# A change to a kernel

A Trainium2 kernel in Tile. Each change is traced through the code before it is run; then its result is given, and at the end why.

## The inputs

From the reference program:

~~~python
D_MODEL = 1024
BATCH = 1
SEQ = 1024
DEPTH = 2
HEAD_DIM = 64
NSA_HEADS = 8
NSA_KV_HEADS = 2
CMP_LEN = 32
CMP_STRIDE = 16
SEL_LEN = 64
SEL_TOPK = 16
NSA_WINDOW = 512
SWA_HEADS = 8
SWA_KV_HEADS = 2
SWA_WINDOW = 128
Q_BLOCK = 128
MLSTM_HEADS = 4
MLSTM_QK_DIM = 128
MLSTM_V_DIM = 256
MLSTM_CHUNK = 64
CONV_WIDTH = 4
FFN_HIDDEN = -(-8 * D_MODEL // (3 * 256)) * 256
RMS_EPS = 1e-6
NEG_INF = -1e30
FORCE_SCORE = 1e9
NSA_REP = NSA_HEADS // NSA_KV_HEADS
SWA_REP = SWA_HEADS // SWA_KV_HEADS
AB_SPLITS = (NSA_HEADS * HEAD_DIM,) + (NSA_KV_HEADS * HEAD_DIM,) * 6 + (NSA_HEADS * 3, SWA_HEADS * HEAD_DIM, SWA_KV_HEADS * HEAD_DIM, SWA_KV_HEADS * HEAD_DIM)
AB_IN = sum(AB_SPLITS)
AB_MIX = (NSA_HEADS + SWA_HEADS) * HEAD_DIM
C_SPLITS = (2 * MLSTM_HEADS * MLSTM_QK_DIM, MLSTM_HEADS * MLSTM_V_DIM, MLSTM_HEADS * MLSTM_V_DIM, MLSTM_HEADS, MLSTM_HEADS)
C_IN = sum(C_SPLITS)
C_MIX = MLSTM_HEADS * MLSTM_V_DIM
kernel_name = 'nsa_swasink_mlstm_hybrid'
~~~

The reference program's inputs, by name, type and shape:

~~~text
x: float32 [1, 1024, 1024]
norm_mix: float32 [2, 1024]
norm_ffn: float32 [2, 1024]
ffn_w_gate: float32 [2, 1024, 2816]
ffn_w_up: float32 [2, 1024, 2816]
ffn_w_down: float32 [2, 2816, 1024]
ab_w_in: float32 [1, 1024, 2072]
ab_gate_bias: float32 [1, 24]
nsa_pos_k: float32 [1, 32, 64]
nsa_pos_v: float32 [1, 32, 64]
nsa_cmp_k_w1: float32 [1, 2048, 64]
nsa_cmp_k_w2: float32 [1, 64, 64]
nsa_cmp_v_w1: float32 [1, 2048, 64]
nsa_cmp_v_w2: float32 [1, 64, 64]
swa_sinks: float32 [1, 8]
ab_w_out: float32 [1, 1024, 1024]
c_w_in: float32 [1, 1024, 3080]
c_conv_w: float32 [1, 4, 1024]
c_conv_b: float32 [1, 1024]
c_igate_bias: float32 [1, 4]
c_fgate_bias: float32 [1, 4]
c_w_out: float32 [1, 1024, 1024]
final_norm: float32 [1024]
~~~

## The kernel

This version passes the check below. Parts that the changes do not touch are left out, as marked.

~~~python
import numpy as np
import concourse.bass as bass
import concourse.tile as tile
from concourse import mybir
from concourse.masks import make_identity
from itertools import chain
F32 = mybir.dt.float32
F32R = mybir.dt.float32r
AF = mybir.ActivationFunctionType
OP = mybir.AluOpType
AX = mybir.AxisListType
PSUM = bass.MemoryType.PSUM
D, T, P, H5 = 1024, 1024, 128, 512
NC = D // P
FFN = 2816
NEG = -1e30
EPS = 1e-6
ORDER = (3, 2, 1, 0)
PAGES = {"x": 16, "h": 16, "k": 20, "w": 12, "q": 8}
PAGE = 520
OX = (("k", "k"), ("k", "q"), ("k", "x"), ("k", "x"))
class Net:
    def __init__(self, tc, a, out):
        self.tc, self.nc, self.a, self.out = tc, tc.nc, a, out
        self.attn = False
    def page(self, tag, name, dt=F32, w=H5):
        n = PAGES[tag]
        t = self.pg.tile([P, 2 * PAGE if tag == "x" else PAGE], dt, name=name, tag=tag, bufs=n)
        return t[:, :w]
    def pair(self, tag, name):
        if tag == "x":
            t = self.page("x", name, F32R, w=2 * H5)
            return t[:, :H5], t[:, H5:]
        return self.page(tag, name, F32R), self.page(tag, name, F32R)
    def acc(self, name="acc"):
        if self.attn == "sinks":
            return self.ps.tile([P, H5], F32, name=name, tag="pb", bufs=3)
        if self.attn:
            return self.ps.tile([P, H5], F32, name=name, tag="pa", bufs=2)
        return self.ps.tile([P, H5], F32, name=name, tag="acc", bufs=3)
    def tmp_ps(self, name="tp"):
        if self.attn:
            return self.ps.tile([P, H5], F32, name=name, tag="T", bufs=2)
        return self.ps.tile([P, H5], F32, name=name, tag="tp", bufs=3)
    def setup(self, ctx):
        tc, nc = self.tc, self.nc
        self.cst = ctx.enter_context(tc.tile_pool(name="cst", bufs=1))
        self.wp = ctx.enter_context(tc.tile_pool(name="wp", bufs=2))
        self.pg = ctx.enter_context(tc.tile_pool(name="pg", bufs=1))
        self.sm = ctx.enter_context(tc.tile_pool(name="sm", bufs=4))
        self.ps = ctx.enter_context(tc.tile_pool(name="ps", bufs=4, space=PSUM))
        self.dr = ctx.enter_context(tc.tile_pool(name="dr", bufs=1, space=bass.MemoryType.DRAM))
    def consts(self):
        nc, a = self.nc, self.a
        self.ident = self.cst.tile([P, P], F32, name="ident")
        make_identity(nc, self.ident)
        self.identr = self.cst.tile([P, P], F32R, name="identr")
        nc.vector.tensor_copy(self.identr, self.ident)
        self.ones = self.cst.tile([P, P], F32, name="ones")
        nc.vector.memset(self.ones, 1.0)
        self.eps = self.cst.tile([P, 1], F32, name="eps")
# ... lines 62 to 64 left out
        rows = self.wp.tile([80, P], F32, name="vrows", tag="vrows", bufs=1)
        at = 0
# ... lines 67 to 73 left out
        self.vec = self.cst.tile([P, 80], F32, name="vec")
        nc.vector.tensor_copy(self.vec, p[:, :80])
    @staticmethod
    def flat(ap):
        n = 1
        for s in ap.shape:
            n *= s
        return bass.AP(tensor=ap.tensor, offset=ap.offset, ap=[[1, n]])
    def v(self, name, i):
        c = self.col[name] + i
        return self.vec[:, c:c + 1]
    def hi_copy(self, out, in_, eng="pool"):
        nc = self.nc
        if eng == "pool":
            nc.gpsimd.tensor_scalar(out, in_, 1.0, 0.0, op0=OP.mult, op1=OP.add)
        elif eng == "act":
            nc.scalar.copy(out, in_)
        else:
            nc.vector.tensor_copy(out, in_)
    def lo_sub(self, out, in_, hi):
        self.nc.vector.tensor_tensor(out, in_, hi.bitcast(F32), op=OP.subtract)
    def parts(self, x, tag, eng):
        hi, lo = self.pair(tag, "hi")
        self.hi_copy(hi, x, eng)
        self.lo_sub(lo, x, hi)
        return hi, lo
    def load_w(self, src, kc, width=256):
        nc = self.nc
        st = self.wp.tile([P, 8, 256], F32, name="ws", tag="ws")
        nc.sync.dma_start(st[:, :kc, :width], src.rearrange("(k p) n -> p k n", p=P))
        return [st[:, :kc, i:min(i + P, width)] for i in range(0, width, P)]
    def split_w(self, st, pool=False):
        nc = self.nc
        kc, n = st.shape[1], st.shape[2]
        w = self.wp.tile([P, 2, 8, P], F32R, name="whl", tag="whl")
        hi, lo = w[:, 0, :kc, :n], w[:, 1, :kc, :n]
        if pool:
            self.hi_copy(hi, st, "pool")
            nc.gpsimd.tensor_tensor(lo, st, hi.bitcast(F32), op=OP.subtract)
        else:
            self.w_i = getattr(self, "w_i", 0) + 1
            self.hi_copy(hi, st, "act" if self.w_i % 2 else "pool")
            self.lo_sub(lo, st, hi)
        return w
    def product(self, ps, w, xs, start=True, stop=True):
        nc = self.nc
        n = len(xs)
        for k, (xh, xl) in enumerate(xs):
            nc.tensor.matmul(ps, w[:, 0, k], xh, start=(start and k == 0), stop=False)
            nc.tensor.matmul(ps, w[:, 0, k], xl, start=False, stop=False)
            nc.tensor.matmul(ps, w[:, 1, k], xh, start=False, stop=(stop and k == n - 1))
    def product_steps(self, ps, w, xs):
        for k in range(0, len(xs), 2):
            for i in (k, k + 1):
                xh, xl = xs[i]
                self.nc.tensor.matmul(ps, w[:, 0, i], xh, start=i == 0, stop=False)
                self.nc.tensor.matmul(ps, w[:, 0, i], xl, start=False, stop=False)
                self.nc.tensor.matmul(ps, w[:, 1, i], xh, start=False, stop=i == len(xs) - 1)
            if k + 2 < len(xs):
                yield
    def load_narrow(self, cols, width):
        nc = self.nc
        st = self.wp.tile([P, 8, 256], F32, name="ws", tag="ws")
        nc.vector.memset(st[:, :, :width], 0.0)
        for src, c in cols:
            nc.sync.dma_start(st[:, :, c:c + src.shape[1]], src.rearrange("(k p) n -> p k n", p=P))
        w = self.wp.tile([P, 2, 8, P], F32R, name="whl", tag="whl")
        hi = w[:, 0, :, 0:width]
        self.hi_copy(hi, st[:, :, :width], "act")
        self.lo_sub(w[:, 0, :, width:2 * width], st[:, :, :width], hi)
        return w[:, 0, :, 0:2 * width]
    def narrow(self, w, hf, out, n, page):
        nc = self.nc
        width = w.shape[2] // 2
        ps = self.tmp_ps()
        for k, (xh, xl) in enumerate(self.xs[hf]):
            nc.tensor.matmul(ps[:2 * width], w[:, k], xh, start=k == 0, stop=False)
            nc.tensor.matmul(ps[:2 * width], w[:, k], xl, start=False, stop=k == NC - 1)
        rb = self.rb(hf)
        nc.vector.tensor_tensor(page, ps[width:width + n], rb[width:width + n], op=OP.mult)
        nc.vector.tensor_tensor(out, ps[:n], rb[:n], op=OP.mult)
        nc.vector.tensor_add(out, out, page)
    def norm_begin(self):
        self.xs = [[None] * NC for _ in range(2)]
        self.sq = [None, None]
    def rsqrt(self, out, ss):
        nc = self.nc
        nc.vector.tensor_scalar(ss, ss, 1.0 / D, EPS, op0=OP.mult, op1=OP.add)
        nc.scalar.activation(out, ss, AF.Ln)
        nc.scalar.activation(out, out, AF.Exp, scale=-0.5)
        nc.vector.tensor_mul(ss, ss, out)
        nc.vector.scalar_tensor_tensor(ss, ss, -0.5, out, op0=OP.mult, op1=OP.mult)
        nc.vector.scalar_tensor_tensor(out, ss, 1.5, out, op0=OP.add, op1=OP.mult)
    def norm_chunk(self, h, hf, c, gname, gi):
        self.norm_parts(h, hf, c, gname, gi)
        self.square(h, hf)
    def norm_parts(self, h, hf, c, gname, gi):
        nc = self.nc
        g = self.v(gname, gi * NC + c)
        xh, xl = self.pair("x", "xh")
        nc.gpsimd.tensor_scalar(xh, h, g, 0.0, op0=OP.mult, op1=OP.add)
        nc.vector.scalar_tensor_tensor(xl, h, g, xh.bitcast(F32), op0=OP.mult, op1=OP.subtract)
        self.xs[hf][c] = (xh, xl)
    def square(self, h, hf):
        nc = self.nc
        if self.sq[hf] is None:
            self.sq[hf] = self.cst.tile([P, H5], F32, name="sqa", tag=f"rb{hf}", bufs=1)
            nc.scalar.activation(self.sq[hf], h, AF.Square)
        else:
            t = self.page("w", "sqt")
            nc.scalar.activation(t, h, AF.Square)
            nc.vector.tensor_add(self.sq[hf], self.sq[hf], t)
    def norm_end(self):
        self.rbs = [None, None]
    def rb(self, hf):
        if self.rbs[hf] is None:
            nc = self.nc
            p = self.ps.tile([P, H5], F32, name="nrm", tag="ts", bufs=3)
            nc.tensor.matmul(p, self.ones, self.sq[hf], start=True, stop=True)
            m = self.page("w", "rm", w=H5)
            nc.vector.tensor_scalar(m, p, 1.0 / D, EPS, op0=OP.mult, op1=OP.add)
            r0 = self.page("w", "r0", w=H5)
            nc.scalar.activation(r0, m, AF.Ln)
            nc.scalar.activation(r0, r0, AF.Exp, scale=-0.5)
            nc.vector.tensor_mul(m, m, r0)
            nc.vector.scalar_tensor_tensor(m, m, -0.5, r0, op0=OP.mult, op1=OP.mult)
            rb = self.rbs[hf] = self.cst.tile([P, H5], F32, name="rb", tag=f"rb{hf}", bufs=1)
            nc.vector.scalar_tensor_tensor(rb, m, 1.5, r0, op0=OP.add, op1=OP.mult)
        return self.rbs[hf]
    def times_r(self, out, ps, hf, scale=1.0):
        nc = self.nc
        if scale == 1.0:
            nc.vector.tensor_tensor(out, ps, self.rb(hf), op=OP.mult)
        else:
            nc.vector.scalar_tensor_tensor(out, ps, scale, self.rb(hf), op0=OP.mult, op1=OP.mult)
    def loads(self):
        nc, a = self.nc, self.a
        x = a["x"].rearrange("b t d -> (b t) d")
        self.xt = {}
        def load(hf, i):
            for j in range(4):
                t = self.xt[hf, i, j] = self.page("k", "xt", w=H5)
                nc.sync.dma_start(t, x[hf * H5 + j * P:hf * H5 + (j + 1) * P, i * H5:(i + 1) * H5])
        load(0, 0)
        self.consts()
        st = self.wp.tile([P, 8, 256], F32, name="ws", tag="ws")
        self.w_first = [st[:, :, i * P:(i + 1) * P] for i in range(2)]
        for i in range(2):
            if i:
                load(0, 1)
            nc.sync.dma_start(self.w_first[i], a["ab_w_in"][0][:, 1816 + i * P:1944 + i * P].rearrange("(k p) n -> p k n", p=P))
        load(1, 0)
        load(1, 1)
    def begin(self):
        nc, xt = self.nc, self.xt
        self.spill = self.dr.tile([NC, P, T], F32, name="spill")
        self.xs = [[None] * NC for _ in range(2)]
        self.rbs = []
        for hf in range(2):
            ss = self.sm.tile([P, 4, 2], F32, name="ss", bufs=1)
            for c in range(NC):
                p = self.tmp_ps()
                for j in range(4):
                    nc.tensor.transpose(p[:, j * P:(j + 1) * P], xt[hf, c // 4, j][:, c % 4 * P:(c % 4 + 1) * P], self.ident)
                h = self.page("h", "h0")
                self.hi_copy(h, p, ("act", "act", "dve")[c % 3])
                nc.sync.dma_start(self.spill[c][:, hf * H5:(hf + 1) * H5], h)
                self.norm_parts(h, hf, c, "nm", 0)
            for j in range(4):
                for i in range(2):
                    nc.scalar.activation(self.page("w", "sqx", w=H5), xt[hf, i, j], AF.Square, accum_out=ss[:, j, i:i + 1])
            r = self.sm.tile([P, 2, 4], F32, name="r1", bufs=1)
            nc.vector.tensor_add(r[:, 0], ss[:, :, 0], ss[:, :, 1])
            self.rsqrt(r[:, 1], r[:, 0])
            dg = self.page("w", "dg", w=H5)
            nc.vector.tensor_tensor(dg.rearrange("p (j t) -> p j t", j=4), self.ident[:, None, :].to_broadcast([P, 4, P]),
                                    r[:, 1, :, None].to_broadcast([P, 4, P]), op=OP.mult)
            p = self.tmp_ps()
            nc.tensor.matmul(p, self.ones, dg, start=True, stop=True)
            rb = self.cst.tile([P, H5], F32, name="rb", tag=f"rb{hf}", bufs=1)
            nc.scalar.copy(rb, p)
            self.rbs.append(rb)
    def attn_consts(self):
        nc, a = self.nc, self.a
        mk = self.at.tile([P, 13, P], F32, name="mk")
        self.mks, self.mkw = mk[:, 0:8], mk[:, 8:13]
        nc.vector.memset(mk, 0.0)
        for m in (self.mks[:, 7], self.mkw[:, 4]):
            nc.gpsimd.affine_select(m, m, [[-1, P]], OP.is_ge, NEG, base=0, channel_multiplier=1)
        nc.gpsimd.affine_select(self.mkw[:, 0], self.mkw[:, 0], [[1, P]], OP.is_gt, NEG, base=0, channel_multiplier=-1)
        self.mkc = self.at.tile([P, 120], F32, name="mkc")
        nc.vector.memset(self.mkc, 0.0)
        nc.gpsimd.affine_select(self.mkc, self.mkc, [[-16, 120]], OP.is_ge, NEG, base=56 * 16 - 31, channel_multiplier=1)
        self.sink = self.at.tile([P, 2, 8], F32, name="sink")
        s = a["swa_sinks"]
        nc.sync.dma_start(self.sink[:, 0], bass.AP(tensor=s.tensor, offset=s.offset, ap=[[0, P], [1, 8]]))
        nc.vector.tensor_scalar(self.sink[:, 1], self.sink[:, 0], -1.0, None, op0=OP.mult)
        self.gbias = self.at.tile([24, 1], F32, name="gbias")
        nc.sync.dma_start(self.gbias, self.flat(a["ab_gate_bias"]).rearrange("(p o) -> p o", o=1))
        self.ig = self.at.tile([P, 8, 24], F32, name="ig")
    def build_k(self, kf, br, hf):
        nc = self.nc
        for g in range(2):
            k = self.page("h" if br < 2 else "k", "K", F32R)
            s, o = slice(64 * g, 64 * g + 64), slice(64 - 64 * g, 128 - 64 * g)
            self.hi_copy(k[s], kf[s], "act")
            self.lo_sub(k[o], kf[s], k[s])
            self.K[br, g, hf] = k
    def build_v(self, vf, br, hf):
        nc = self.nc
        p = self.tmp_ps()
        for j in range(4):
            nc.tensor.transpose(p[:, j * P:(j + 1) * P], vf[:, j * P:(j + 1) * P], self.ident)
        pv = p.rearrange("p (j g d) -> p j g d", j=4, g=2)
        for g in range(2):
            vt = self.page("h" if br < 2 else "k", "V", F32R)
            vv = vt.rearrange("p (j h d) -> p j h d", j=4, h=2)
            nc.scalar.copy(vv[:, :, 0], pv[:, :, g])
            nc.vector.tensor_tensor(vv[:, :, 1], pv[:, :, g], vv[:, :, 0].bitcast(F32), op=OP.subtract)
            self.V[br, g, hf] = vt
    def ab_in(self):
        nc, a = self.nc, self.a
        w_in = a["ab_w_in"][0]
        self.K, self.V = {}, {}
        self.qs = self.dr.tile([2, 2, H5, T], F32, name="qs")
        self.kvs = {}
        QA, KC, VC, KS, VS, KW, VW, G, QB, KB, VB = (0, 512, 640, 768, 896, 1024, 1152, 1280, 1304, 1816, 1944)
        def q_tile(kind, mt):
            def f(ps, hf):
                q = self.page("w", "qf")
                self.times_r(q, ps, hf, 0.125)
                qh, ql = self.parts(q, "w", "act")
                for i, t in enumerate((qh, ql)):
                    nc.sync.dma_start(self.qs[kind, i, mt * P:(mt + 1) * P, hf * H5:(hf + 1) * H5], t.bitcast(F32))
            return f
        def k_tile(br):
            def f(ps, hf):
                kf = self.page("w", "kf")
                self.times_r(kf, ps, hf)
                self.build_k(kf, br, hf)
            return f
        def v_tile(br):
            def f(ps, hf):
                vf = self.page("w", "vf")
                self.times_r(vf, ps, hf)
                self.build_v(vf, br, hf)
            return f
        def c_tile(kv):
            def f(ps, hf):
                if hf == 0:
                    self.kvs[kv] = self.at.tile([P, 1040], F32, name="kvs", bufs=1)
                for g in range(2):
                    s = slice(64 * g, 64 * g + 64)
                    for q in range(2):
                        nc.vector.tensor_tensor(self.kvs[kv][64 * q:64 * q + 64, g * H5 + hf * 256:g * H5 + (hf + 1) * 256],
                                                ps[s, q::2], self.rb(hf)[s, q::2], op=OP.mult)
                if hf:
                    self.compress(kv)
            return f
        def g_part():
            w = self.load_narrow([(w_in[:, G:G + 24], 0)], 32)
            for hf in range(2):
                z = self.page("w", "gz")[0:24]
                self.narrow(w, hf, z, 24, self.page("w", "gz2")[0:24])
                nc.vector.tensor_scalar(z, z, self.gbias, -1.0, op0=OP.add, op1=OP.mult)
                nc.vector.tensor_scalar(z, z, 88.0, None, op0=OP.min)
                nc.scalar.activation(z, z, AF.Exp)
                p = self.tmp_ps()
                for j in range(4):
                    nc.tensor.transpose(p[:, j * 24:j * 24 + 24], z[:, j * P:(j + 1) * P], self.ident[:24, :24])
                nc.vector.tensor_scalar(self.ig[:, hf * 4:hf * 4 + 4].rearrange("p a b -> p (a b)"), p[:, :96],
                                        1.0, None, op0=OP.add)
                yield
        def part(c0, fs):
            ws = self.w_first if c0 == KB else self.load_w(w_in[:, c0:c0 + 256], NC)
            order = [(0, 0), (1, 0), (0, 1), (1, 1)] if c0 == KB else [(0, 0), (0, 1), (1, 0), (1, 1)]
            sw = {}
            for i, hf in order:
                if i not in sw:
                    sw[i] = self.split_w(ws[i])
                ps = self.acc()
                yield from self.product_steps(ps, sw[i], self.xs[hf])
                fs[i](ps, hf)
                yield
        first = [(KB, [k_tile(2), v_tile(2)]), (QB, [q_tile(1, 0), q_tile(1, 1)]),
                 (QB + 256, [q_tile(1, 2), q_tile(1, 3)])]
        second = [(KC, [c_tile(0), c_tile(1)]), (KS, [k_tile(0), v_tile(0)]), (KW, [k_tile(1), v_tile(1)]),
                  (QA, [q_tile(0, 0), q_tile(0, 1)])]
        third = [(QA + 256, [q_tile(0, 2), q_tile(0, 3)])]
        first, second, third = [[part(*x) for x in xs] for xs in (first, second, third)]
        return chain(*first), chain(*second, g_part()), chain(*third)
    def log_sigmoid(self, out, z):
        nc = self.nc
        n = z.shape[0]
        t = self.page("w", "lst")[0:n, 0:z.shape[1]]
        nc.vector.scalar_tensor_tensor(t, z, -1.0, z, op0=OP.mult, op1=OP.min)
        nc.scalar.activation(t, t, AF.Exp)
        nc.scalar.activation(t, t, AF.Ln, bias=1.0)
        nc.vector.scalar_tensor_tensor(out, z, 0.0, t, op0=OP.min, op1=OP.subtract)
    def compress(self, kv):
        nc, a = self.nc, self.a
        nb = 63
        w1 = [self.page("k", "cw1", w=H5).rearrange("p (i e) -> p i e", e=64) for _ in range(2)]
        for i in range(2):
            nc.sync.dma_start(w1[i], a["nsa_cmp_k_w1" if kv == 0 else "nsa_cmp_v_w1"][0][1024 * i:1024 * i + 1024]
                              .rearrange("(i q) e -> q i e", q=P))
        w1 = [w1[i // 8][:, i % 8] for i in range(16)]
        w2 = self.at.tile([64, 64], F32, name="cw2", tag=f"cw2{kv}")
        nc.sync.dma_start(w2, a["nsa_cmp_k_w2" if kv == 0 else "nsa_cmp_v_w2"][0])
        pos = self.page("w", "pos")[0:16, 0:P]
        nc.sync.dma_start(pos, a["nsa_pos_k" if kv == 0 else "nsa_pos_v"][0].rearrange("(i q) d -> i (q d)", q=2))
        pp = self.tmp_ps()
        nc.tensor.transpose(pp[:, :16], pos, self.ident[:16, :16])
        kvs = self.kvs[kv]
        nc.vector.tensor_copy(kvs[:, 1024:1040], pp[:, :16])
        ps = self.tmp_ps()
        for i in range(16):
            nc.tensor.matmul(ps[:64, :129], w1[i], kvs[:, i:i + 1025:8], start=(i == 0), stop=(i == 15))
        bias = self.at.tile([64, 1], F32, name="cbias", tag=f"cbias{kv}")
        nc.vector.tensor_copy(bias, ps[:64, 128:129])
        s = self.page("w", "cs", w=P)[0:64]
        nc.scalar.activation(s, ps[:64, :P], AF.Silu, bias=bias)
        po = self.tmp_ps()
        if kv == 0:
            nc.tensor.matmul(po[:64, :P], w2, s, start=True, stop=True)
        for g in range(2):
            if kv == 0:
                c = slice(64 * g, 64 * g + nb)
                k = self.at.tile([P, 64], F32R, name=f"kc{g}")
                nc.vector.memset(k.bitcast(F32), 0.0)
                nc.scalar.copy(k[0:64, :nb], po[:64, c])
                nc.vector.tensor_tensor(k[64:128, :nb], po[:64, c], k[0:64, :nb].bitcast(F32), op=OP.subtract)
                self.Kc[g] = k
            else:
                c = slice(64 * g, 64 * g + 64)
                nc.tensor.matmul(po[:nb, c], s[:, 64 * g:64 * g + nb], w2, start=True, stop=True)
                vt = self.at.tile([P, P], F32R, name=f"vtc{g}")
                nc.vector.memset(vt.bitcast(F32), 0.0)
                nc.scalar.copy(vt[:nb, 0:64], po[:nb, c])
                nc.vector.tensor_tensor(vt[:nb, 64:128], po[:nb, c], vt[:nb, 0:64].bitcast(F32), op=OP.subtract)
                self.Vc[g] = vt
    def load_q(self, kind, g, n):
        nc = self.nc
        qa, qb = self.pair("q", "qa")
        for i, t in enumerate((qa, qb)):
            src = self.qs[kind, i, 256 * g:256 * g + 256, n * P:(n + 1) * P].rearrange("(r d) q -> d r q", d=64)
            for k in range(2):
                self.last_q = nc.sync.dma_start(t[64 * k:64 * k + 64].bitcast(F32).rearrange("d (r q) -> d r q", r=4), src)
        return qa, qb
    def key_parts(self, br, g, lo, hi):
        out, at = [], 0
        while lo <= hi:
            hf = lo // 4
            e = min(hi, hf * 4 + 3)
            out.append((self.K[br, g, hf][:, (lo % 4) * P:(e % 4 + 1) * P], at))
            at += (e - lo + 1) * P
            lo = e + 1
        return out
    def units(self, kind, g, n):
        def vals(br, first):
            return [self.V[br, g, j // 4][:, (j % 4) * P:(j % 4 + 1) * P] for j in range(first, n + 1)]
        mks, mkw = (m.rearrange("p a b -> p (a b)") for m in (self.mks, self.mkw))
        if kind == 0:
# ... lines 437 to 441 left out
        first = max(0, n - 1)
        w = (n + 1 - first) * P
        return [(3, self.key_parts(2, g, first, n), w, self.mkw[:, 0:5:4] if n else self.mkw[:, 4], vals(2, first))]
    def pinned(self, ins):
        return self.tc.keep_in_program_order(ins)
    def scores(self, q, unit, g, n):
        nc = self.nc
        br, parts, w, mask, _ = unit
        qa, qb = q
        st = self.sm.tile([P, 4, 4], F32, name="st", bufs=6)
        es = []
        two = br < 3 and n >= 4
        def tile():
            if two:
                return self.ps.tile([P, 2 * H5], F32, name="S", bufs=2)
            return self.ps.tile([P, H5], F32, name="S1", bufs=3)
        def products(p, at, r):
            for k, c in parts:
                for i, qq in enumerate((qa, qb)):
                    nc.tensor.matmul(p[:, at + c:at + c + k.shape[1]], qq[:, r * P:(r + 1) * P], k,
                                     start=i == 0, stop=i == 1, skip_group_check=True)
# ... lines 463 to 479 left out
        at = max(0, n - 4) * P if br == 2 and two else 0
# ... lines 481 to 510 left out
    def weights(self, unit, g, n, st, es):
# ... lines 512 to 525 left out
        for r in range(4):
            nc.gpsimd.tensor_scalar(es[r][:, :w], es[r][:, :w], f[:, r:r + 1], 0.0, op0=OP.mult, op1=OP.add)
    def values(self, unit, es, po, first, last):
        nc = self.nc
        br, _, w, _, vals = unit
        n = min(P, w)
        late = None
        def products(j, v, eh, el):
            self.pinned(nc.tensor.matmul(po, v[:n], eh[:n], start=first and j == 0, stop=False))
            self.pinned(nc.tensor.matmul(po, v[:n], el[:n], start=False, stop=last and j == len(vals) - 1))
# ... lines 536 to 549 left out
    def outputs(self, kind, g, n, po):
# ... lines 551 to 559 left out
        for i in range(2):
            nc.sync.dma_start(self.os[i, r0:r0 + 256, n * P:(n + 1) * P].rearrange("(r d) q -> d r q", d=64),
                              o[64 * i:64 * i + 64].bitcast(F32).rearrange("d (r q) -> d r q", r=4))
    def blocks(self, todo):
        work, pos = [], []
        for i, b in enumerate(todo):
            sizes = [1, b[2] + 1, min(b[2], 4) + 1] if b[0] == 0 else [min(b[2], 1) + 1]
            for k, size in enumerate(sizes):
                work.append((b, k, k == len(sizes) - 1))
                pos.append((i + sum(sizes[:k]) / sum(sizes), size / sum(sizes)))
        pos += [(len(todo) + i, 1) for i in range(2)]
        qs, done, late = {}, [], None
        def ahead(i):
            if i < len(todo):
                qs[todo[i]] = self.load_q(*todo[i])
        ahead(0)
        ahead(1)
        for i in range(len(work) + 2):
            tiles, sc = iter(()), iter(())
            per = 1
            if i > 1:
                b, k, last = work[i - 2]
                unit = done[i - 2][2]
                if k == 0:
                    po = self.acc("po")
                tiles = self.values(unit, done[i - 2][1], po, k == 0, last)
                per = -(-len(unit[4]) // 4)
            if i < len(work):
                b, j, _ = work[i]
                if j == 0:
                    ahead(todo.index(b) + 2)
                    us = self.units(*b)
                sc = self.scores(qs[b], us[j], b[1], b[2])
            if 0 < i <= len(work):
                st, es, u = done[i - 1]
                self.weights(u, work[i - 1][0][1], work[i - 1][0][2], st, es)
            res, end = None, None
            self.attn = "sinks" if pos[i][0] < 24 else "nsa"
            for r in range(5):
                res = next(sc, res)
                if r == 0 and late:
                    late()
                    late = None
                for k in range(per):
                    x = next(tiles, None)
                    if callable(x):
                        end = x
                    yield pos[i][0] + pos[i][1] * (r * per + k + 1) / (5 * per)
            for x in tiles:
                if callable(x):
                    end = x
            for res in sc:
                pass
            if i < len(work):
                done.append((*res, us[j]))
            if end:
                def late(end=end, args=work[i - 2][0], po=po, last=work[i - 2][2]):
                    end()
                    if last:
                        self.outputs(*args, po)
        late()
    def mixer_ab(self):
        nc, tc = self.nc, self.tc
        self.Kc, self.Vc = {}, {}
        self.attn = "sinks"
        with tc.tile_pool(name="at", bufs=1) as self.at:
            self.attn_consts()
            self.os = self.dr.tile([2, 1024, T], F32, name="os")
            first, second, third = self.ab_in()
            for _ in first:
                pass
            self.h = [[None] * NC for _ in range(2)]
            todo = [(1, g, n) for n in range(8) for g in range(2)]
            todo += [(0, 0, n) for n in range(4)] + [(0, 1, n) for n in range(4)]
            todo += [(0, g, n) for n in range(4, 8) for g in range(2)]
            def squares(steps):
                for done in steps:
                    if done:
                        if done[0] == 0:
                            self.norm_begin()
                        self.square(self.h[0][done[0]], 0)
                    yield
            beside = [(0.0, 0.0, 15.5, 74, second), (15.5, 15.5, 17.9, 16, third),
                      (18.0, 18.6, 26.4, 32, self.ab_out(range(4, 8), (0, 1))),
                      (26.9, 27.8, 31.0, 16, squares(self.ab_out(range(0, 4), (0,)))),
                      (31.8, 32.4, 33.9, 8, self.ab_out(range(0, 2), (1,)))]
            done = [0] * len(beside)
            for at in self.blocks(todo):
                for i, (load, start, end, steps, gen) in enumerate(beside):
                    want = max(steps * (at - start) / (end - start), at >= load)
                    while done[i] < want and next(gen, self) is not self:
                        done[i] += 1
            for _ in chain(*(x[4] for x in beside)):
                pass
            last = self.ab_out(range(2, 4), (1,))
            next(last)
            for c in range(NC):
                self.norm_parts(self.h[0][c], 0, c, "nf", 0)
            for step in last:
                if step:
                    self.norm_chunk(self.h[1][step[0]], 1, step[0], "nf", 0)
        self.attn = False
        self.norm_end()
    def ab_out(self, chunks, hfs):
        nc = self.nc
        w_out = self.a["ab_w_out"][0]
        c0, n = chunks[0], len(chunks)
        xs = {hf: [] for hf in hfs}
        for hf in hfs:
            for c in chunks:
                t = self.page("x", "oh", F32R, w=2 * H5)
                with self.behind():
                    nc.sync.dma_start(t.bitcast(F32).rearrange("p (i t) -> p i t", i=2),
                                      self.os[:, c * P:(c + 1) * P, hf * H5:(hf + 1) * H5].rearrange("i p t -> p i t"))
                xs[hf].append((t[:, :H5], t[:, H5:]))
        yield
        for c2 in range(4):
            ws = self.load_w(w_out[P * c0:P * (c0 + n), c2 * 256:(c2 + 1) * 256], n)
            for i in range(2):
                c = c2 * 2 + i
                w = self.split_w(ws[i])
                for hf in hfs:
                    if c0 == 4:
                        h = self.h[hf][c] = self.page("k", "h")
                        with self.behind():
                            nc.sync.dma_start(h, self.spill[c][:, hf * H5:(hf + 1) * H5])
                    h = self.h[hf][c]
                    ps = self.acc()
                    yield from self.product_steps(ps, w, xs[hf])
                    nc.vector.tensor_add(h, h, ps)
                    yield c, hf
    def behind(self):
        return self.tc.issue_after(self.last_q.ins)
    def mix_out(self, w_out, layer, xs):
        nc = self.nc
        self.norm_begin()
        self.h = [[None] * NC for _ in range(2)]
        for c2 in range(4):
            ws = self.load_w(w_out[:, c2 * 256:(c2 + 1) * 256], NC)
            for i, w in enumerate(ws):
                c = c2 * 2 + i
                w = self.split_w(w)
                for hf in range(2):
                    h = self.page("h", "h")
                    nc.sync.dma_start(h, self.spill[c][:, hf * H5:(hf + 1) * H5])
                    ps = self.acc()
                    self.product(ps, w, xs[hf])
                    nc.vector.tensor_add(h, h, ps)
                    self.h[hf][c] = h
                    self.norm_chunk(h, hf, c, "nf", layer)
        self.norm_end()
    def ffn(self, layer, last):
        nc, a = self.nc, self.a
        wg, wu, wd = (a[f"ffn_w_{n}"][layer] for n in ("gate", "up", "down"))
        xs = self.xs
        self.hg = {}
        groups = [(i, min(i + 4, 22)) for i in range(0, 22, 4)] if last else [(max(i, 0), i + 4) for i in range(-2, 22, 4)]
        for c0, c1 in groups:
            hid = {}
            for m in range(c0, c1, 2):
                wgs = self.load_w(wg[:, m * P:(m + 2) * P], NC)
                wus = self.load_w(wu[:, m * P:(m + 2) * P], NC)
                for i in range(2):
                    wgi, wui = self.split_w(wgs[i]), self.split_w(wus[i])
                    for hf in range(2):
                        pg = self.acc("pg")
                        self.product(pg, wgi, xs[hf])
                        self.rb(hf)
                        pu = self.acc("pu")
                        self.product(pu, wui, xs[hf])
                        g = self.page("w", "g")
                        self.times_r(g, pg, hf)
                        silu = nc.scalar.activation(g, g, AF.Silu)
                        u = self.page("w", "u")
                        self.times_r(u, pu, hf)
                        nc.vector.tensor_mul(u, g, u)
                        hid[m + i, hf] = self.parts(u, "k" if last else "h", "pool")
            final = c1 == 22
            if final and last:
                with self.tc.issue_after(silu.ins):
                    nc.scalar.preload_act_table_set("natural_log_exp_and_others")
                self.finish(wd, c0, hid)
                return
            if final:
                self.norm_begin()
            for c2 in range(4):
                ws = self.load_w(wd[c0 * P:c1 * P, c2 * 256:(c2 + 1) * 256], c1 - c0)
                for i, w in enumerate(ws):
                    c = c2 * 2 + i
                    w = self.split_w(w)
                    for hf in range(2):
                        ps = self.acc()
                        self.product(ps, w, [hid[k, hf] for k in range(c0, c1)])
                        h = self.h[hf][c]
                        nc.vector.tensor_add(h, h, ps)
                        if final:
                            nc.sync.dma_start(self.spill[c][:, hf * H5:(hf + 1) * H5], h)
                            self.norm_chunk(h, hf, c, "nm", layer + 1)
            if last and c1 == 20:
                self.transpose_h()
        self.norm_end()
    def transpose_h(self):
        nc = self.nc
# ... lines 763 to 775 left out
    def finish(self, wd, c0, hid):
        nc = self.nc
        st = self.wp.tile([P, 8, 256], F32, name="ws", tag="ws").rearrange("p (k a) b -> p k (a b)", k=2)
        nc.sync.dma_start(st, wd[c0 * P:(c0 + 2) * P, :].rearrange("(k p) n -> p k n", p=P))
        ws = []
        for k in range(2):
            w = self.wp.tile([P, 2, 8, P], F32R, name="whl", tag="whl").rearrange("p i k n -> p i (k n)")
            self.hi_copy(w[:, 0], st[:, k], "act" if k else "pool")
            self.lo_sub(w[:, 1], st[:, k], w[:, 0])
            ws.append(w)
        for n in range(8):
            hf, s = n // 4, slice(n % 4 * P, (n % 4 + 1) * P)
            ss = self.sm.tile([P, 4], F32, name="fs", bufs=2)
            for i in range(2):
                d = slice(i * H5, (i + 1) * H5)
                p = self.acc("fin")
                for k in range(2):
                    xh, xl = hid[c0 + k, hf]
                    nc.tensor.matmul(p, xh[:, s], ws[k][:, 0, d], start=k == 0, stop=False)
                    nc.tensor.matmul(p, xl[:, s], ws[k][:, 0, d], start=False, stop=False)
                    nc.tensor.matmul(p, xh[:, s], ws[k][:, 1, d], start=False, stop=k == 1)
                h = self.ht[n, i]
                nc.vector.tensor_add(h, h, p)
                nc.scalar.activation(self.page("w", "sqf"), h, AF.Square, accum_out=ss[:, i:i + 1])
            nc.vector.tensor_add(ss[:, 2:3], ss[:, 0:1], ss[:, 1:2])
            self.rsqrt(ss[:, 3:4], ss[:, 2:3])
            for i in range(2):
                h = self.ht[n, i]
                if i or n == 7:
                    nc.vector.scalar_tensor_tensor(h, h, ss[:, 3:4], self.fin[i], op0=OP.mult, op1=OP.mult)
                else:
                    nc.scalar.activation(h, h, AF.Copy, scale=ss[:, 3:4])
                    nc.gpsimd.tensor_tensor(h, h, self.fin[i], op=OP.mult)
                nc.sync.dma_start(self.out[0, n * P:(n + 1) * P, i * H5:(i + 1) * H5], h)
    def mixer_c(self):
        with self.tc.tile_pool(name="ml", bufs=1) as self.ml:
            self.c_body()
        self.mix_out(self.a["c_w_out"][0], 1, self.ox)
    def c_gates(self):
# ... lines 815 to 817 left out
        ml = lambda shape, name: self.ml.tile(shape, F32, name=name)
        bias = ml([32, 2], "gb")
# ... lines 820 to 825 left out
        for hf in range(2):
# ... lines 827 to 883 left out
        self.Md = self.dr.tile([32, P], F32, name="Md")
# ... lines 885 to 905 left out
    def c_in(self, h):
        nc = self.nc
        w_in = self.a["c_w_in"][0]
        st = self.wp.tile([P, 8, 256], F32, name="ws", tag="ws")
# ... lines 910 to 956 left out
    def c_rec(self, h):
        nc = self.nc
        C = self.page("q", "C", w=257)
        for hf in range(2):
# ... lines 961 to 983 left out
            for j in range(4):
# ... lines 985 to 990 left out
                pn = self.ps.tile([P, H5], F32, name="pn", tag="ts", bufs=3)[:, :257]
                nc.tensor.matmul(pn, e[:, s], va, start=True, stop=True)
                if n:
                    pi = self.ps.tile([P, H5], F32, name="pi", tag="ts", bufs=3)[:, :257]
# ... lines 995 to 1006 left out
                den = self.sm.tile([P, 2], F32, name="den")
# ... lines 1008 to 1020 left out
    def c_og(self, h):
        nc = self.nc
        ws = self.load_w(self.a["c_w_in"][0][:, 2048 + h * 256:2048 + (h + 1) * 256], NC)
        for i in range(2):
            w = self.split_w(ws[i])
            c = 2 * h + i
            for hf in range(2):
                ps = self.acc()
                self.product(ps, w, self.xs[hf])
                og = self.page("w", "og", w=H5)
                self.times_r(og, ps, hf)
                nc.scalar.activation(og, og, AF.Sigmoid)
                o = self.o[c, hf]
                tag = OX[h][hf]
                nc.vector.tensor_mul(og, o, og)
                self.ox[hf][c] = self.parts(og, tag, "pool")
                yield
    def run(self):
        from contextlib import ExitStack
        with ExitStack() as ctx:
            self.setup(ctx)
            self.loads()
            self.begin()
            self.mixer_ab()
            self.ffn(0, False)
            self.mixer_c()
            self.ffn(1, True)
_INS = ["x", "norm_mix", "norm_ffn", "ffn_w_gate", "ffn_w_up", "ffn_w_down", "ab_w_in", "ab_gate_bias", "nsa_pos_k",
        "nsa_pos_v", "nsa_cmp_k_w1", "nsa_cmp_k_w2", "nsa_cmp_v_w1", "nsa_cmp_v_w2", "swa_sinks", "ab_w_out", "c_w_in",
        "c_conv_w", "c_conv_b", "c_igate_bias", "c_fgate_bias", "c_w_out", "final_norm"]
def kernel(**inputs):
    import concourse.bacc as bacc
    from concourse.bass_utils import run_bass_kernel_spmd
    nc = bacc.Bacc("TRN2", target_bir_lowering=False, num_devices=1, dynamic_dma_scratch_size=2048)
    arrays, args = {}, {}
    for name in _INS:
        x = np.ascontiguousarray(inputs[name])
        arrays[f"in_{name}"] = x
        args[name] = nc.dram_tensor(f"in_{name}", x.shape, mybir.dt.from_np(x.dtype), kind="ExternalInput").ap()
    out = nc.dram_tensor("out", (1, T, D), F32, kind="ExternalOutput").ap()
    with tile.TileContext(nc, auto_bufs=True) as tc:
        Net(tc, args, out).run()
    r = run_bass_kernel_spmd(nc, [arrays], core_ids=[0])
    return r.results[0]["out"]
~~~

## The check

Each version is built for the chip and then run in the instruction-level simulator with its race detector on. The run must end, and the outputs must be finite and agree with the reference within bounds. A version can fail by a data race, a semaphore race, a deadlock, NaN or inf, wrong values, a read of memory that it has not written, or a refusal by the build. The simulator fills memory that was never written with NaN and refuses most reads of bytes that still belong to an earlier tile. Tile gives a tile its slot at its first write; tiles of one tag take their slots in the order in which the code first writes them, while other ready work may be reordered; a deadlock over slots is found when the kernel is built. The race detector takes semaphore waits and drains, with what follows from them, as order. Queue order serves between TensorE's matmuls and transposes, except in the row-tile case below; on another engine it does not order a compute instruction's write after an earlier compute instruction's read, whatever the distance. It also counts as data races, when nothing orders them, two engines on one PSUM bank and 32-partition quadrant, reads included; two matmuls from different row tiles of one tiling mode into one bank and quadrant; and two Pool instructions in which different Q7 cores both read or both write the same 16 partitions, the cores being counted from each operand's start partition. A wait on an engine's compute instruction covers its earlier compute instructions. Most reads of SBUF or PSUM bytes last written under another tensor's name are refused, padding included.

## Change 1, to the kernel above

~~~diff
--- before.py
+++ after.py
@@ -29,8 +29,8 @@
         return t[:, :w]
     def pair(self, tag, name):
         if tag == "x":
-            t = self.page("x", name, F32R, w=2 * H5)
-            return t[:, :H5], t[:, H5:]
+            t = self.page("x", name, F32R, w=2 * PAGE)
+            return t[:, :H5], t[:, PAGE:PAGE + H5]
         return self.page(tag, name, F32R), self.page(tag, name, F32R)
     def acc(self, name="acc"):
         if self.attn == "sinks":
@@ -177,7 +177,7 @@
     def square(self, h, hf):
         nc = self.nc
         if self.sq[hf] is None:
-            self.sq[hf] = self.cst.tile([P, H5], F32, name="sqa", tag=f"rb{hf}", bufs=1)
+            self.sq[hf] = self.cst.tile([P, PAGE], F32, name="sqa", tag=f"rb{hf}", bufs=1)[:, :H5]
             nc.scalar.activation(self.sq[hf], h, AF.Square)
         else:
             t = self.page("w", "sqt")
@@ -188,7 +188,7 @@
     def rb(self, hf):
         if self.rbs[hf] is None:
             nc = self.nc
-            p = self.ps.tile([P, H5], F32, name="nrm", tag="ts", bufs=3)
+            p = self.acc("nrm") if self.attn else self.ps.tile([P, H5], F32, name="nrm", tag="ts", bufs=3)
             nc.tensor.matmul(p, self.ones, self.sq[hf], start=True, stop=True)
             m = self.page("w", "rm", w=H5)
             nc.vector.tensor_scalar(m, p, 1.0 / D, EPS, op0=OP.mult, op1=OP.add)
@@ -197,7 +197,7 @@
             nc.scalar.activation(r0, r0, AF.Exp, scale=-0.5)
             nc.vector.tensor_mul(m, m, r0)
             nc.vector.scalar_tensor_tensor(m, m, -0.5, r0, op0=OP.mult, op1=OP.mult)
-            rb = self.rbs[hf] = self.cst.tile([P, H5], F32, name="rb", tag=f"rb{hf}", bufs=1)
+            rb = self.rbs[hf] = self.cst.tile([P, PAGE], F32, name="rb", tag=f"rb{hf}", bufs=1)[:, :H5]
             nc.vector.scalar_tensor_tensor(rb, m, 1.5, r0, op0=OP.add, op1=OP.mult)
         return self.rbs[hf]
     def times_r(self, out, ps, hf, scale=1.0):
@@ -250,27 +250,29 @@
                                     r[:, 1, :, None].to_broadcast([P, 4, P]), op=OP.mult)
             p = self.tmp_ps()
             nc.tensor.matmul(p, self.ones, dg, start=True, stop=True)
-            rb = self.cst.tile([P, H5], F32, name="rb", tag=f"rb{hf}", bufs=1)
+            rb = self.cst.tile([P, PAGE], F32, name="rb", tag=f"rb{hf}", bufs=1)[:, :H5]
             nc.scalar.copy(rb, p)
             self.rbs.append(rb)
     def attn_consts(self):
         nc, a = self.nc, self.a
-        mk = self.at.tile([P, 13, P], F32, name="mk")
+        misc = self.misc = self.at.tile([P, 2125], F32, name="misc")
+        self.kvc = self.at.tile([P, 3 * P], F32R, name="kvc")
+        mk = misc[:, :13 * P].rearrange("p (a b) -> p a b", b=P)
         self.mks, self.mkw = mk[:, 0:8], mk[:, 8:13]
         nc.vector.memset(mk, 0.0)
         for m in (self.mks[:, 7], self.mkw[:, 4]):
             nc.gpsimd.affine_select(m, m, [[-1, P]], OP.is_ge, NEG, base=0, channel_multiplier=1)
         nc.gpsimd.affine_select(self.mkw[:, 0], self.mkw[:, 0], [[1, P]], OP.is_gt, NEG, base=0, channel_multiplier=-1)
-        self.mkc = self.at.tile([P, 120], F32, name="mkc")
+        self.mkc = misc[:, 1664:1784]
         nc.vector.memset(self.mkc, 0.0)
         nc.gpsimd.affine_select(self.mkc, self.mkc, [[-16, 120]], OP.is_ge, NEG, base=56 * 16 - 31, channel_multiplier=1)
-        self.sink = self.at.tile([P, 2, 8], F32, name="sink")
+        self.sink = misc[:, 1784:1800].rearrange("p (a b) -> p a b", b=8)
         s = a["swa_sinks"]
         nc.sync.dma_start(self.sink[:, 0], bass.AP(tensor=s.tensor, offset=s.offset, ap=[[0, P], [1, 8]]))
         nc.vector.tensor_scalar(self.sink[:, 1], self.sink[:, 0], -1.0, None, op0=OP.mult)
-        self.gbias = self.at.tile([24, 1], F32, name="gbias")
+        self.gbias = misc[:24, 2122:2123]
         nc.sync.dma_start(self.gbias, self.flat(a["ab_gate_bias"]).rearrange("(p o) -> p o", o=1))
-        self.ig = self.at.tile([P, 8, 24], F32, name="ig")
+        self.ig = misc[:, 1800:1992].rearrange("p (a b) -> p a b", b=24)
     def build_k(self, kf, br, hf):
         nc = self.nc
         for g in range(2):
@@ -355,13 +357,12 @@
                 yield from self.product_steps(ps, sw[i], self.xs[hf])
                 fs[i](ps, hf)
                 yield
-        first = [(KB, [k_tile(2), v_tile(2)]), (QB, [q_tile(1, 0), q_tile(1, 1)]),
-                 (QB + 256, [q_tile(1, 2), q_tile(1, 3)])]
-        second = [(KC, [c_tile(0), c_tile(1)]), (KS, [k_tile(0), v_tile(0)]), (KW, [k_tile(1), v_tile(1)]),
-                  (QA, [q_tile(0, 0), q_tile(0, 1)])]
+        first = [(KB, [k_tile(2), v_tile(2)]), (QB, [q_tile(1, 0), q_tile(1, 1)])]
+        second = [(QB + 256, [q_tile(1, 2), q_tile(1, 3)]), (KC, [c_tile(0), c_tile(1)]),
+                  (KS, [k_tile(0), v_tile(0)]), (KW, [k_tile(1), v_tile(1)]), (QA, [q_tile(0, 0), q_tile(0, 1)])]
         third = [(QA + 256, [q_tile(0, 2), q_tile(0, 3)])]
         first, second, third = [[part(*x) for x in xs] for xs in (first, second, third)]
-        return chain(*first), chain(*second, g_part()), chain(*third)
+        return chain(first[0], g_part(), first[1]), chain(*second), chain(*third)
     def log_sigmoid(self, out, z):
         nc = self.nc
         n = z.shape[0]
@@ -378,7 +379,7 @@
             nc.sync.dma_start(w1[i], a["nsa_cmp_k_w1" if kv == 0 else "nsa_cmp_v_w1"][0][1024 * i:1024 * i + 1024]
                               .rearrange("(i q) e -> q i e", q=P))
         w1 = [w1[i // 8][:, i % 8] for i in range(16)]
-        w2 = self.at.tile([64, 64], F32, name="cw2", tag=f"cw2{kv}")
+        w2 = self.misc[:64, 1992 + 64 * kv:2056 + 64 * kv]
         nc.sync.dma_start(w2, a["nsa_cmp_k_w2" if kv == 0 else "nsa_cmp_v_w2"][0])
         pos = self.page("w", "pos")[0:16, 0:P]
         nc.sync.dma_start(pos, a["nsa_pos_k" if kv == 0 else "nsa_pos_v"][0].rearrange("(i q) d -> i (q d)", q=2))
@@ -389,7 +390,7 @@
         ps = self.tmp_ps()
         for i in range(16):
             nc.tensor.matmul(ps[:64, :129], w1[i], kvs[:, i:i + 1025:8], start=(i == 0), stop=(i == 15))
-        bias = self.at.tile([64, 1], F32, name="cbias", tag=f"cbias{kv}")
+        bias = self.misc[:64, 2120 + kv:2121 + kv]
         nc.vector.tensor_copy(bias, ps[:64, 128:129])
         s = self.page("w", "cs", w=P)[0:64]
         nc.scalar.activation(s, ps[:64, :P], AF.Silu, bias=bias)
@@ -399,7 +400,7 @@
         for g in range(2):
             if kv == 0:
                 c = slice(64 * g, 64 * g + nb)
-                k = self.at.tile([P, 64], F32R, name=f"kc{g}")
+                k = self.kvc[:, 64 * g:64 * g + 64]
                 nc.vector.memset(k.bitcast(F32), 0.0)
                 nc.scalar.copy(k[0:64, :nb], po[:64, c])
                 nc.vector.tensor_tensor(k[64:128, :nb], po[:64, c], k[0:64, :nb].bitcast(F32), op=OP.subtract)
@@ -407,7 +408,7 @@
             else:
                 c = slice(64 * g, 64 * g + 64)
                 nc.tensor.matmul(po[:nb, c], s[:, 64 * g:64 * g + nb], w2, start=True, stop=True)
-                vt = self.at.tile([P, P], F32R, name=f"vtc{g}")
+                vt = self.kvc[:, P + P * g:2 * P + P * g]
                 nc.vector.memset(vt.bitcast(F32), 0.0)
                 nc.scalar.copy(vt[:nb, 0:64], po[:nb, c])
                 nc.vector.tensor_tensor(vt[:nb, 64:128], po[:nb, c], vt[:nb, 0:64].bitcast(F32), op=OP.subtract)
@@ -629,7 +630,7 @@
             for _ in first:
                 pass
             self.h = [[None] * NC for _ in range(2)]
-            todo = [(1, g, n) for n in range(8) for g in range(2)]
+            todo = [(1, g, n) for g in range(2) for n in range(8)]
             todo += [(0, 0, n) for n in range(4)] + [(0, 1, n) for n in range(4)]
             todo += [(0, g, n) for n in range(4, 8) for g in range(2)]
             def squares(steps):
@@ -637,12 +638,19 @@
                     if done:
                         if done[0] == 0:
                             self.norm_begin()
+                            self.norm_end()
                         self.square(self.h[0][done[0]], 0)
                     yield
-            beside = [(0.0, 0.0, 15.5, 74, second), (15.5, 15.5, 17.9, 16, third),
+                self.rb(0)
+                yield
+            def parts():
+                for c in range(NC):
+                    self.norm_parts(self.h[0][c], 0, c, "nf", 0)
+                    yield
+            beside = [(0.0, 0.0, 13.6, 80, second), (14.0, 14.0, 17.8, 16, third),
                       (18.0, 18.6, 26.4, 32, self.ab_out(range(4, 8), (0, 1))),
-                      (26.9, 27.8, 31.0, 16, squares(self.ab_out(range(0, 4), (0,)))),
-                      (31.8, 32.4, 33.9, 8, self.ab_out(range(0, 2), (1,)))]
+                      (26.9, 27.8, 31.0, 17, squares(self.ab_out(range(0, 4), (0,)))),
+                      (31.8, 32.4, 33.9, 9, self.ab_out(range(0, 2), (1,))), (32.4, 32.4, 33.9, 8, parts())]
             done = [0] * len(beside)
             for at in self.blocks(todo):
                 for i, (load, start, end, steps, gen) in enumerate(beside):
@@ -651,15 +659,15 @@
                         done[i] += 1
             for _ in chain(*(x[4] for x in beside)):
                 pass
+            self.attn = False
             last = self.ab_out(range(2, 4), (1,))
             next(last)
-            for c in range(NC):
-                self.norm_parts(self.h[0][c], 0, c, "nf", 0)
+            head = self.ffn_head()
+            next(head)
             for step in last:
                 if step:
                     self.norm_chunk(self.h[1][step[0]], 1, step[0], "nf", 0)
-        self.attn = False
-        self.norm_end()
+            next(head)
     def ab_out(self, chunks, hfs):
         nc = self.nc
         w_out = self.a["ab_w_out"][0]
@@ -667,11 +675,11 @@
         xs = {hf: [] for hf in hfs}
         for hf in hfs:
             for c in chunks:
-                t = self.page("x", "oh", F32R, w=2 * H5)
+                t = self.pair("x", "oh")
                 with self.behind():
-                    nc.sync.dma_start(t.bitcast(F32).rearrange("p (i t) -> p i t", i=2),
-                                      self.os[:, c * P:(c + 1) * P, hf * H5:(hf + 1) * H5].rearrange("i p t -> p i t"))
-                xs[hf].append((t[:, :H5], t[:, H5:]))
+                    for i in range(2):
+                        nc.sync.dma_start(t[i].bitcast(F32), self.os[i, c * P:(c + 1) * P, hf * H5:(hf + 1) * H5])
+                xs[hf].append(t)
         yield
         for c2 in range(4):
             ws = self.load_w(w_out[P * c0:P * (c0 + n), c2 * 256:(c2 + 1) * 256], n)
@@ -708,7 +716,27 @@
                     self.h[hf][c] = h
                     self.norm_chunk(h, hf, c, "nf", layer)
         self.norm_end()
-    def ffn(self, layer, last):
+    def gated(self, wg, wu, hf, tag):
+        nc = self.nc
+        pg = self.acc("pg")
+        self.product(pg, wg, self.xs[hf])
+        self.rb(hf)
+        pu = self.acc("pu")
+        self.product(pu, wu, self.xs[hf])
+        g = self.page("w", "g")
+        self.times_r(g, pg, hf)
+        self.silu = nc.scalar.activation(g, g, AF.Silu)
+        u = self.page("w", "u")
+        self.times_r(u, pu, hf)
+        nc.vector.tensor_mul(u, g, u)
+        return self.parts(u, tag, "pool")
+    def ffn_head(self):
+        self.head = {}
+        for i in range(2):
+            w = [self.split_w(self.load_w(self.a[f"ffn_w_{n}"][0][:, i * P:(i + 1) * P], NC, P)[0]) for n in ("gate", "up")]
+            self.head[i, 0] = self.gated(*w, 0, "h")
+            yield
+    def ffn(self, layer, last, head=()):
         nc, a = self.nc, self.a
         wg, wu, wd = (a[f"ffn_w_{n}"][layer] for n in ("gate", "up", "down"))
         xs = self.xs
@@ -722,21 +750,13 @@
                 for i in range(2):
                     wgi, wui = self.split_w(wgs[i]), self.split_w(wus[i])
                     for hf in range(2):
-                        pg = self.acc("pg")
-                        self.product(pg, wgi, xs[hf])
-                        self.rb(hf)
-                        pu = self.acc("pu")
-                        self.product(pu, wui, xs[hf])
-                        g = self.page("w", "g")
-                        self.times_r(g, pg, hf)
-                        silu = nc.scalar.activation(g, g, AF.Silu)
-                        u = self.page("w", "u")
-                        self.times_r(u, pu, hf)
-                        nc.vector.tensor_mul(u, g, u)
-                        hid[m + i, hf] = self.parts(u, "k" if last else "h", "pool")
+                        if (m + i, hf) in head:
+                            hid[m + i, hf] = head[m + i, hf]
+                        else:
+                            hid[m + i, hf] = self.gated(wgi, wui, hf, "k" if last else "h")
             final = c1 == 22
             if final and last:
-                with self.tc.issue_after(silu.ins):
+                with self.tc.issue_after(self.silu.ins):
                     nc.scalar.preload_act_table_set("natural_log_exp_and_others")
                 self.finish(wd, c0, hid)
                 return
@@ -1042,7 +1062,7 @@
             self.loads()
             self.begin()
             self.mixer_ab()
-            self.ffn(0, False)
+            self.ffn(0, False, self.head)
             self.mixer_c()
             self.ffn(1, True)
 _INS = ["x", "norm_mix", "norm_ffn", "ffn_w_gate", "ffn_w_up", "ffn_w_down", "ab_w_in", "ab_gate_bias", "nsa_pos_k",
~~~

### Trace

1. Hunks in order.
- `pair`, x tag: the low half moves from column 512 to 520 of a 1040-wide tile.
- `square`, `rb`, `begin`: tiles of tags `rb0` and `rb1` go from 512 to 520 columns. `rb` takes its PSUM from `acc` during attention.
- `attn_consts`, `compress`: small tiles become columns of `misc` [P,2125] and `kvc` [P,384].
- `ab_in`: `g_part` moves into `first`, and the QB+256 part moves into `second`.
- `todo`: sink blocks run group 0, n 0..7, then group 1.
- `squares`, `parts`, `beside`: `rb(0)` and eight `norm_parts` move beside attention.
- The tail of `mixer_ab`: `attn=False` comes earlier, and `ffn_head` is interleaved.
- `ab_out`: one load becomes two DMAs into a pair.
- `ffn`: the body becomes `gated`, with `head` reused.

2. x pages. `page` makes `[P, 2 * PAGE]` = 1040 columns. The halves are 0..511 and 520..1031, both inside. Columns 512..519 and 1032..1039 of a pair's tile are written by nobody, and no printed line reads them. `ab_out` fills both halves: `t[i].bitcast(F32)` is [128,512] from `self.os[i, c*P:(c+1)*P, ...]`, the same shape.

3. `misc` columns: mk 0..1663 (13*128), mkc 1664..1783 (120), sink 1784..1799 (16), ig 1800..1991 (192), cw2 1992..2055 and 2056..2119, cbias 2120 and 2121, gbias 2122. Nothing overlaps. `kvc`: kc 0..63 and 64..127, vtc 128..255 and 256..383. Every piece has its writer under the new name: memsets for mk, mkc and each K/V slice, DMA for sink[:,0], gbias and cw2, `tensor_copy` for bias. Row 1 of sink comes from `tensor_scalar`, and ig from `g_part`. All users of one tile are tracked by Tile, so sharing can add waits but drops none.

4. Space, in bytes per partition with tiles rounded to 32. Old `at` pieces: 6656+480+64+32+768+512+64+512+1024 = 10112. New: 8512+1536 = 10048. Tags `rb0` and `rb1` add 32 each, giving 10112. The attention phase keeps its total. In `mixer_c` the `cst` pool is 64 bytes larger. The `ml` tiles are partly left out, so that total cannot be formed; the growth is small.

5. Do sink queries exist before `load_q`? `first` now writes only `q_tile(1,0)` and `(1,1)`, rows 0..255, which is group 0. Blocks 0..7 are group 0. Group 1 begins at block 8, loaded by `ahead` at block 6, position 6. Each part takes 4 products with 3+1 yields = 16 steps, so `second` has 5*16 = 80, matching the constant. Its first 16 steps finish by 13.6*16/80 = 2.72. The write precedes the read in code, and Tile orders the DRAM tile.

6. Block 16, (0,0,0), is loaded at work 14. The last yield of work 13 is at 14.0, and 80*14/13.6 exceeds 80, so QA, K, V and compression have been issued by then. Block 20, (0,1,0), is loaded at block 18. The last yield before that is 18.0, above 17.8, so `third` (16 steps) is complete.

7. Is `ig` ready? `g_part` now runs in `first`, after `attn_consts` loaded gbias, with `self.attn == "sinks"`, so `tmp_ps` gives tag T. `rb(hf)` returns the entry that `begin` appended. That closes it.

8. `squares`: `ab_out(range(0,4),(0,))` yields 1+8*2 = 17 times, then `self.rb(0)` runs on the next call. The constant 17 reaches 17 at position 31.0. The next yield makes `want` exceed it, so `rb(0)` is issued shortly after 31.0, and before 32.4 in any case. The last yield is (7,0), so all eight squares are in `sq[0]`.

9. Does `norm_begin` discard live state? It replaces `self.xs` after position 26.9, when `second` and `third` have ended. `ab_out` holds its own local `xs`. The added `norm_end` clears both `rbs`, so the old scale cannot be returned by mistake. Later `rbs[0]` survives because the final `norm_end` was removed, and `rbs[1]` stays None until `ffn`.

10. Slots in `rb(0)`: the matmul reads `sq[0]` in tag `rb0`, and the new rb is first written after m and r0 are computed, when the matmul has released `sq[0]`. One buffer suffices. PSUM tag `pa` has two: `po` of the current block and `nrm`. The preceding `ps` is freed by `tensor_add(h, h, ps)`, and `nrm` by `tensor_scalar(m, p, ...)`. Neither needs the later `po`. Using `ts` in this phase would have added banks; the conditional avoids that.

11. `parts` from 32.4: h[0][c] has received chunks 4..7 and 0..3, since `squares` is exhausted by then. It writes eight x pages. With the two pages of `ab_out(range(0,2),(1,))` that is ten of sixteen, apart from any page hidden lines use. `scores` and `weights` are partly left out, so the tag of `es` is not visible.

12. Tail: 8 x pages for half 0, 2 for `last`, 8 for half 1. The pair for c=6 is the seventeenth and waits for the `oh` pages, which the c=7 product frees. That product needs w, h, xs and an `acc` bank, none of which comes from the c=6 pair; other ready work may pass it. No cycle.

13. `ffn_head`, first call: `load_w(..., NC, P)[0]` is [128,8,128], and `split_w` fills two `whl` slots, read by `pg` and `pu`. Two of three `acc` banks are used. `xs[0]` is full after the drain. The second call, after `last`, sets `head[1,0]` before its yield. Columns i*P equal `wgs[i]` of group (0,2).

14. `h` tag: head takes 4 pages, then (0,1) and (1,1) take 4 more, giving the same 8 for group (0,2). K and V of attention have had their last reads. In `ffn`, `wgi` and `wui` still serve half 1. With `head=()` in layer 1, every pair goes through `gated`, and `self.silu` is the last one as before.

15. PSUM under `acc` after attention: the tag switch happens one stage earlier, in code after `late()`. Tile waits for the released banks and, as the Trainium skill's PSUM page asks, two engines must not touch one bank and quadrant together; each accumulator is its own tile. No two open groups share a bank.

16. Weighing: no fault followed to an end. The riskiest new accesses are the group 1 query load at block 6, closed by 16 of 80 steps ending at 2.72, and `rb(0)` inside attention, closed by `self.acc("nrm") if self.attn`. Remaining doubt is slot pressure in left-out lines and 64 bytes in `mixer_c`. The forecast is a pass.

Verdict before the run: it passes the check (chance of passing: 77 in 100).

### Result

The version passed the check. It also gave the right result on a Trainium2 chip.

## Why change 1 passed

A near version produced NaN or inf:

~~~text
NonfiniteError: qs_393 has 16384 nan elements, 50%
~~~

From that version to this one (the hunks that bear on the fault; 10 others are left out):

~~~diff
--- before.py
+++ after.py
@@ -646,5 +648,5 @@
                     self.norm_parts(self.h[0][c], 0, c, "nf", 0)
                     yield
-            beside = [(0.0, 0.0, 15.5, 80, second), (15.5, 15.5, 17.9, 16, third),
+            beside = [(0.0, 0.0, 13.6, 80, second), (14.0, 14.0, 17.8, 16, third),
                       (18.0, 18.6, 26.4, 32, self.ab_out(range(4, 8), (0, 1))),
                       (26.9, 27.8, 31.0, 17, squares(self.ab_out(range(0, 4), (0,)))),
~~~

The order of the `qs` writes and the `load_q` reads is set by the pacing constants in `beside`; the code decides the case. Tile orders a read only after writes already issued.

Block 16, `(0, 0, 0)`, is loaded by `ahead(todo.index(b) + 2)` at the start of block 14. The last yield before that is at 14.0. `second` has 5 parts of 16 steps, 80 in all, with QA last. In it `q_tile(0, 0)` stores at steps 68 and 72, and `q_tile(0, 1)` at 76 and 80.

The near version has `(0.0, 0.0, 15.5, 80, second)`: 80 * 14 / 15.5 = 72.3, so 73 steps run. Rows 0..127 are stored and rows 128..255 are not. One load takes 64 * 4 * 128 = 32768 elements, of which 16384 are then unwritten: the message's count and its 50%. The message names `qs_393`, not the pair; with the printed `todo`, no other load of `qs` runs before its stores at this pacing.

The passing line `(0.0, 0.0, 13.6, 80, second)` wants 82.4 steps at 14.0, so all 80 have run. In the kernel before the change, `second` had 64 steps before `g_part`, and 74 * 14 / 15.5 = 66.8 covered them.

The layout hunks leave this order alone.

The trace in hindsight. The forecast was right. Step 6 decided it: `80*14/13.6` is 82.4, above 80, so QA is stored before block 14 loads block 16. The near run breaks at exactly this place. Step 16 ranked the group 1 load and `rb(0)` as riskiest, though the group 1 load needs 12 steps by position 6 and 36 have run (80 * 6 / 13.6 = 35.3); step 6 had the narrow margins, 13.6 against 14.0 and 17.8 against 18.0. The result settles the doubts in steps 4, 11 and 12 for this build: space in `mixer_c`, the x pages beside the left-out `scores` and `weights`, and the wait for the seventeenth pair. Steps 4 and 11 rested partly on left-out lines.

To carry over. When a change adds steps to a generator paced beside other work, recompute for each prefetch how many steps have run at the last yield before it, and compare that with the step that stores the last bytes it reads.
